# A change to a kernel

A Trainium2 kernel in raw Bass. Each change is traced through the code before it is run; then its result is given, and at the end why.

## The inputs

From the reference program:

~~~python
D_MODEL = 1024
BATCH = 1
SEQ = 512
DEPTH = 2
CHUNK = 64
HEAD_DIM = 64
ATT_HEADS = 6
ATT_WIDTH = ATT_HEADS * HEAD_DIM
ATT_LEFT_CHUNKS = 8
ATT_BAND = (ATT_LEFT_CHUNKS + 1) * CHUNK
REL_CLIP = 128
CONV_WIDTH = D_MODEL // 4
CONV_KERNEL = 31
RET_HEADS = 6
RET_WIDTH = RET_HEADS * HEAD_DIM
D_MIX = ATT_WIDTH + CONV_WIDTH + RET_WIDTH
D_IN = 3 * ATT_WIDTH + 2 * CONV_WIDTH + 4 * RET_WIDTH
SPLITS = (ATT_WIDTH, 2 * ATT_WIDTH, 3 * ATT_WIDTH,
          3 * ATT_WIDTH + 2 * CONV_WIDTH,
          3 * ATT_WIDTH + 2 * CONV_WIDTH + RET_WIDTH,
          3 * ATT_WIDTH + 2 * CONV_WIDTH + 2 * RET_WIDTH,
          3 * ATT_WIDTH + 2 * CONV_WIDTH + 3 * RET_WIDTH)
D_FF = 4 * D_MODEL
ROPE_BASE = 10000.0
EPS = 1e-6
NEG_INF = -1e30
DEPTH_2 = 1
N_HEADS = 8
V_DIM = 2 * HEAD_DIM
ROPE_THETA = 10000.0
Q_BLOCK = 128
SSM_GROUP = 16
SSM_GROUPS = 32
SSM_WIDTH = SSM_GROUP * SSM_GROUPS
SSM_STATE = 64
DT_MIN = 0.001
DT_MAX = 0.1
D_FF_2 = 2816
CONV_WIDTH_2 = 3
def setup_inputs(seed=0):
    out = dict(first_inputs(seed))
    for name, value in second_inputs(seed + 1).items():
        if name != "x":
            out[name + "_2"] = value
    return out
def setup_inputs(seed=0):
    import zlib
    import numpy as np
    out = dict(_drawn_inputs(seed))
    spreads = {}
    factors = {'norm_mlp_pre': 2.988,
     'norm_mlp_post': 3.139,
     'conv_ln_g': 3.327,
     'conv_ln_b': 3.584,
     'norm1_gain_2': 8.0,
     'q_norm_gain_2': 8.0,
     'k_norm_gain_2': 8.0,
     'lambda_q1_2': 8.0,
     'lambda_k1_2': 8.0,
     'lambda_q2_2': 64.0,
     'lambda_k2_2': 64.0,
     'subln_gain_2': 28.855,
     'ssm_a_re_2': 64.0,
     'ssm_a_im_2': 64.0,
     'ssm_log_dt_2': 64.0,
     'ssm_b_re_2': 64.0,
     'ssm_b_im_2': 64.0,
     'ssm_c_re_2': 64.0,
     'ssm_c_im_2': 64.0,
     'b_glu_2': 36.384,
     'norm2_gain_2': 7.668,
     'conv_b_2': 7.76}
    for name, (base, spread) in spreads.items():
        noise = np.random.default_rng([zlib.crc32(name.encode()), seed]).standard_normal(out[name].shape)
        drawn = base * np.exp(spread * noise) if base else spread * noise
        out[name] = __import__('jax').numpy.asarray(drawn.astype(out[name].dtype))
    for name, factor in factors.items():
        out[name] = (out[name] * factor).astype(out[name].dtype)
    return out
~~~

## The kernel

This version passes the check below. Parts that the changes do not touch are left out, as marked.

~~~python
import itertools
from contextlib import ExitStack
import numpy as np
import concourse.bass as bass
from concourse import mybir
ALU = mybir.AluOpType
ACT = mybir.ActivationFunctionType
AX_X = mybir.AxisListType.X
F32 = mybir.dt.float32
F32R = mybir.dt.float32r
P = 128
T = 512
NT = T // P
D = 1024
KD = D // P
EPS = 1e-6
DEPTH = 2
HD = 64
# ... lines 19 to 26 left out
UNIT = 2048
# ... lines 28 to 32 left out
N_UP2 = D_FF_2 // G2
# ... lines 34 to 47 left out
for _name, _w in (("g0", KD), ("g2", KD), ("qg", 1), ("kg", 1), ("subln", 1), ("a_re", NS), ("a_im", NS),
                  ("log_dt", NS), ("d", 4), ("b_glu", 4), ("conv", N_UP2 * 16)):
# ... lines 50 to 52 left out
IN_GROUPS = [("cu", 3 * W3, 2 * CW, 4), ("aq", 0, W3, 3), ("ak", W3, W3, 3), ("av", 2 * W3, W3, 0),
# ... lines 54 to 69 left out
U_SECOND = 2 * (1 + 4 + 2 + 2 + 2 + 2 + 2) + 1 + 2 + 3 * N_UP2
# ... lines 71 to 104 left out
def apart(eng, sem, value, seen):
    eng.wait_ge(sem, value)
    eng.sem_inc(seen, 1)
# ... lines 108 to 124 left out
    passes(eng, c, (n - 3) // 2, per, body)
    body((n - 3) // 2)
    down(n - 1, 0)
def mlp_steps(eng, c, step, last):
    passes(eng, c, N_UP - 2, PER_STEP, step)
    last()
def half_slot(w, n):
    return w[n // 2][:, n % 2 * SW * 2:(n % 2 + 1) * SW * 2].rearrange("p (k n) -> p k n", k=2)
def quarter(raw, n):
    return raw[:].rearrange("p (k n) -> p k n", k=2)[:, :, n * SW:(n + 1) * SW]
def build(nc, a, out):
    with ExitStack() as ctx:
        m = memory(nc)
        m.bank = [ctx.enter_context(nc.psum_tensor(f"bank{i}", [P, T], F32)) for i in range(4)]
        m.quad = ctx.enter_context(nc.psum_tensor("bank4", [P, 4, T], F32))
        m.bank += [m.quad[:, i, :] for i in range(4)]
        m.x_park = nc.dram_tensor("x_park", (P, NT * D), F32, kind="Internal").ap()
        m.bias_table = nc.dram_tensor("bias_table", (DEPTH, 6, P * N_BIAS), F32, kind="Internal").ap()
        s = {name: ctx.enter_context(nc.semaphore(name)) for name in SEMAPHORES}
        block = ctx.enter_context(nc.Block())
        @block.sync
        def _(sp):
            loads(sp, a, m, s, out)
        @block.gpsimd
        def _(pool):
            low_parts(pool, m, s)
        @block.tensor
        def _(pe):
            products(pe, m, s)
        @block.scalar
        def _(act):
            functions(act, a, m, s)
        @block.vector
        def _(dve):
            arithmetic(dve, m, s)
SEMAPHORES = [
    "x_loaded0", "x_loaded1", "x_loaded2", "x_loaded3", "x_loaded4", "x_loaded5", "x_loaded6", "x_loaded7",
    "stored",
    "const_loaded", "tmul_loaded", "cmat_loaded",
    "f_clear",
    "d_loaded0", "d_loaded1", "hid_ready", "h_sum", "t_made", "q_lo", "p_hi",
    "table_made",
    "layer_loaded",
    "rope_loaded", "decay_loaded",
    "eps_loaded",
    "bias_loaded",
    "table_loaded",
    "x_parked", "x_back",
    "taps_clear", "u_ready", "spread", "kernel_made", "glu_done",
    "arena_free",
    "w_loaded0", "w_loaded1",
    "w_hi",
    "split_ready",
    "slot_seen", "scores_seen",
    "half_done",
    "squares_made", "squares_added", "rstd",
    "post_squared", "post_summed", "post_rooted", "diag_made",
    "act_hi", "act_lo",
    "x_new", "f_done",
    "x_kept",
    "lo_piece",
    "eps_row",
    "gate_sig", "in_ready", "in_scaled",
    "conv_step",
    "act_step", "dve_step",
    "table_scaled",
    "rotated", "swapped0", "swapped1",
    "probs", "probs_scaled",
    "rough_root",
    "centred", "squared", "normed", "silu",
    "h_hi", "h_lo",
    "param_act", "param_dve",
    "trig_ready",
    "craw_loaded", "ctab_made",
    "turned",
    "pool_step",
    "skip_added",
    "gate_ready",
    "probs_turned", "att_turned",
    "state_ready",
# ... lines 205 to 211 stand in the diff
    "result_ready",
] + [f"full{i}" for i in range(8)] + [f"free{i}" for i in range(8)]
class Memory:
    pass
def memory(nc):
    top = [nc.sbuf_base]
    def put(name, shape, dt=F32, at=None):
        size = 4 * int(np.prod(shape[1:]))
        if at is None:
            at = (top[0] + 63) // 64 * 64
            top[0] = at + size
        assert at + size <= nc.sbuf_usable_end, (name, at + size, nc.sbuf_usable_end)
        return nc.alloc_sbuf_tensor_at(name, shape, dt, offset=at)
    m = Memory()
    m.act_hi = put("act_hi", [P, KD, T], F32R)
    m.act_lo = put("act_lo", [P, KD, T], F32R)
    m.w_hi = [put(f"w_hi{i}", [P, UNIT], F32R) for i in range(2)]
    m.w_lo = [put(f"w_lo{i}", [P, UNIT], F32R) for i in range(2)]
    arena = (top[0] + 63) // 64 * 64
    top[0] = arena + ARENA_KB * 1024
    m.x = put("x", [P, KD, T])
    x_at = top[0] - 4 * NT * D
    m.raw = [put(f"raw{i}", [P, UNIT]) for i in range(2)]
    m.cmat = put("cmat", [P, 5, P])
    m.ident, m.avg256, m.blk64, m.avg128, m.rot = (m.cmat[:, i, :] for i in range(5))
    m.rope = put("rope", [P, 2, T])
    m.cos, m.sin = m.rope[:, 0, :], m.rope[:, 1, :]
    m.lcol = put("lcol", [P, N_LC])
    m.q_scale = put("q_scale", [P, 2, 8, NT], at=top[0] - 4 * N_LC)
    m.scol = put("scol", [P, N_SC])
    m.kcol = put("kcol", [P, 3])
    m.eps, m.half_pi, m.per_d = (m.kcol[:, i:i + 1] for i in range(3))
    m.small = put("small", [P, 56])
    m.tmul = put("tmul", [P, TURN_A + TURN_B])
    m.std, m.rstd_post, m.rstd = m.small[:, 0:4], m.small[:, 4:8], m.small[:, 8:12]
    m.nmax, m.rowsum, m.rcp = m.small[:, 12:16], m.small[:, 16:20], m.small[:, 20:24]
    m.lam = m.small[:, 24:32]
    m.eps_col = m.small[:, 32:36]
    m.half_sums, m.post_sum, m.post_std = m.small[:, 40:48], m.small[:, 48:52], m.small[:, 52:56]
    m.par = put("par", [P, N_PAR, NS])
    m.rrow = put("rrow", [P, T])
    m.sin_t, m.cos_t = (put(f"turn_table{i}", [P, NS, TURN_A + TURN_B]) for i in range(2))
    top[0] = (top[0] + 63) // 64 * 64
    m.gate = put("gate", [P, 4, T])
    late_at = top[0]
    top[0] += 4 * 4 * T
    assert top[0] <= nc.sbuf_usable_end, top[0]
    def ar(name, shape, kb, dt=F32):
        assert kb * 1024 + 4 * int(np.prod(shape[1:])) <= ARENA_KB * 1024, name
        return put(name, shape, dt, at=arena + int(kb * 1024))
    m.squares = [ar(f"squares{i}", [P, T], 4 + 2 * i) for i in range(4)]
    m.sums = ar("sums", [P, T], 12)
    m.diag = ar("diag", [P, NT, P], 30)
    m.unused = ar("unused", [P, T], 28)
    m.f = ar("f", [P, KD, T], 40)
    m.qT = ar("qT", [P, B3, T], 0)
    m.kT = ar("kT", [P, B3, T], 6)
    m.v = ar("v", [P, NT, W3], 12)
    m.rqT = ar("rqT", [P, B3, T], 18)
    m.rkT = ar("rkT", [P, B3, T], 24)
    m.rv = ar("rv", [P, NT, W3], 30)
    m.gT = ar("gT", [P, B3, T], 36)
    m.decay = ar("decay", [P, 6, T], 42)
    m.btab = ar("btab", [P, 6, T], 54)
    m.ypad = ar("ypad", [P, CB, TAPS - 1 + T], 66)
    m.conv = ar("conv", [P, CB, T], 70.5)
    m.sig = ar("sig", [P, 2, T], 74.5)
    m.pr = ar("pr", [P, 4, T], 78.5)
    m.pt = ar("pt", [P, 3, T], 86.5)
    m.h_hi = [ar(f"h_hi{i}", [P, 4, T], 16 * i, F32R) for i in range(2)]
    m.h_lo = [ar(f"h_lo{i}", [P, 4, T], 8 + 16 * i, F32R) for i in range(2)]
    m.q_hi = ar("q_hi", [P, 7, 2, T // 2], 0, F32R)
    m.q_lo = ar("q_lo", [P, 7, 2, T // 2], 14, F32R)
    m.w_sum = [ar(f"w_sum{i}", [P, 2, SW], 58 + 4 * i) for i in range(4)]
    m.l_hi = [ar(f"l_hi{i}", [P, T], 58 + 4 * i, F32R) for i in range(4)]
    m.l_lo = [ar(f"l_lo{i}", [P, T], 60 + 4 * i, F32R) for i in range(4)]
    m.act2 = ar("act2", [P, 4, T], 74)
    m.h_sum = ar("h_sum", [P, 2, T // 2], 82)
    m.both_first = ar("both_first", [P, T], 56)
    m.hid = ar("hid", [P, 4, T], 72)
    m.hid2 = ar("hid2", [P, 2, T], 80)
    m.q2 = ar("q2", [P, KD, T], 0)
    m.k2 = ar("k2", [P, KD, T], 16)
    m.a_hi = ar("a_hi", [P, KD, T], 16, F32R)
    m.a_lo = ar("a_lo", [P, KD, T], 0, F32R)
    m.lam4 = ar("lam4", [P, 4, HD], 64)
# ... lines 298 to 315 left out
    m.partner = [ar(f"partner{i}", [P, T], 68 + 2 * i) for i in range(2)]
# ... lines 317 to 331 left out
def loads(sp, a, m, s, out):
# ... lines 333 to 338 left out
    def load(*parts, loaded="w_loaded"):
# ... lines 340 to 342 left out
        for to, of in parts:
            sp.dma_start(to(m.raw[slot]), of).then_inc(s[f"{loaded}{slot}"], 16)
        if beside:
            beside.pop(0)()
    def into(k, width, lo=0, n=None):
        return lambda r: r[:, 0:k * width].rearrange("p (k n) -> p k n", k=k)[:, :, lo:lo + (n or width)]
# ... lines 349 to 353 left out
    def layer(l):
# ... lines 355 to 362 left out
        for g, (_, c0, n, _) in enumerate(IN_GROUPS):
# ... lines 364 to 390 left out
    for to, of in ((m.b_pow[:, 0], a["bmat"]), (m.braw[:], a["braw"]), (m.rope[:], a["rope2"]),
                   (m.lam4[:].rearrange("p r d -> p (r d)"), a["lam4"].to_broadcast([P, 4 * HD]))):
        sp.dma_start(to, of).then_inc(s["table_loaded"], 16)
# ... lines 394 to 408 left out
    def up(g, _):
        for r in range(0, D, KU * P):
            load(*[(into(KU, GROUP, i * G2, G2), rows(a["w_up_2"], 0, r, KU, g * G2 + i * D_FF_2, G2)) for i in range(2)])
    def down(g, _):
        load(*[(into(2, D, i * GROUP, GROUP), rows(a["w_down_2"], 0, g * G2, 2, i * GROUP, GROUP)) for i in range(2)])
    mlp_order(sp, c, up, down, N_UP2, PER_PASS_2)
# ... lines 415 to 418 left out
def low_parts(pool, m, s):
    c = Counts()
    unit = [0]
    pool.sem_inc(s["split_ready"], 2)
# ... lines 423 to 440 left out
    def factor_lo(n, of):
        pool.wait_ge(s["w_hi"], c.up("w_hi"))
        pool.tensor_tensor(half_slot(m.w_lo, n), of, half_slot(m.w_hi, n).bitcast(F32), ALU.subtract).then_inc(s["q_lo"], 1)
        c.up("q_lo")
    def raw_free():
        pool.wait_ge(s["q_lo"], c.at("q_lo"))
        pool.sem_inc(s["split_ready"], 1)
    def mlp_step(beside=(), last=False):
# ... lines 449 to 462 left out
        lo()
        next(iter(beside), None)
    def lo(n=UNIT):
        slot = unit[0] % 2
        unit[0] += 1
        pool.wait_ge(s["w_hi"], c.up("w_hi"))
        pool.tensor_tensor(m.w_lo[slot][:, 0:n], m.raw[slot][:, 0:n], m.w_hi[slot][:, 0:n].bitcast(F32),
                           ALU.subtract).then_inc(s["split_ready"], 1)
    def pair(_):
        lo()
        lo()
# ... lines 474 to 486 left out
    def pre_norm(beside=()):
        lo()
# ... lines 489 to 501 left out
    def output_tables():
# ... lines 503 to 508 left out
        link(pool.tensor_tensor(c_re, re, wide(C_RE), ALU.mult))
        link(pool.tensor_tensor(t, im, wide(C_IM), ALU.mult))
        yield
        link(pool.tensor_tensor(c_re, c_re, t, ALU.subtract))
        link(pool.tensor_tensor(c_mi, im, wide(C_RE), ALU.mult))
        yield
        link(pool.tensor_tensor(t, re, wide(C_IM), ALU.mult))
        link(pool.tensor_tensor(c_mi, c_mi, t, ALU.add))
        yield
        link(pool.tensor_tensor(c_mi, m.zero[:].rearrange("p (n o) -> p n o", o=1).to_broadcast([P, NS, 32]), c_mi, ALU.subtract))
        for j in range(SUB):
            to_re, to_mi = (m.ctab[i][:, j + 1] if j < SUB - 1 else m.ctab_end[i][:] for i in range(2))
            yield
            link(pool.tensor_tensor(to_re, c_re, wide(POW_RE + j), ALU.mult))
            link(pool.tensor_tensor(t, c_mi, wide(POW_IM + j), ALU.mult))
            yield
            link(pool.tensor_tensor(to_re, to_re, t, ALU.add))
            link(pool.tensor_tensor(to_mi, c_mi, wide(POW_RE + j), ALU.mult))
            yield
            link(pool.tensor_tensor(t, c_re, wide(POW_IM + j), ALU.mult))
            link(pool.tensor_tensor(to_mi, to_mi, t, ALU.subtract))
        pool.sem_inc(s["ctab_made"], 1)
    def turns(b):
        shape = [P, 4, TURN_A, TURN_B]
        wide = lambda x: x[:].rearrange("p (s a b) -> p s a b", s=4, a=TURN_A)
        sin, cos, both = wide(m.sin_n[b]), wide(m.cos_n[b]), wide(m.both if b else m.both_first)
        of = slice(4 * b, 4 * b + 4)
        (sa, sb), (ca, cb) = ((x[:, of, 0:TURN_A].rearrange("p s (a o) -> p s a o", o=1).to_broadcast(shape),
                               x[:, of, TURN_A:].rearrange("p s (o b) -> p s o b", o=1).to_broadcast(shape)) for x in (m.sin_t, m.cos_t))
        if b == 0:
            pool.wait_ge(s["trig_ready"], 2)
        if b == 3:
            pool.wait_ge(s["x_parked"], 16)
        pool.tensor_tensor(sin, sa, cb, ALU.mult)
        link(pool.tensor_tensor(both, ca, sb, ALU.mult))
        yield
        link(pool.tensor_tensor(sin, sin, both, ALU.add))
        pool.tensor_tensor(cos, ca, cb, ALU.mult)
        yield
        link(pool.tensor_tensor(both, sa, sb, ALU.mult))
        link(pool.tensor_tensor(cos, cos, both, ALU.subtract))
        pool.sem_inc(s["turned"], 1)
    def whole(steps):
        for _ in steps:
            pass
    def layer(l):
        widths = [KU * n for _, _, n, _ in IN_GROUPS for _ in range(2)]
        for i, n in enumerate(widths[3:]):
            lo(n)
            if i == 2:
                scale_rows(m.qT[:])
            if i == 4:
                scale_rows(m.kT[:])
        lo()
        scale_rows(m.gT[:])
        tables = itertools.chain(output_tables(), turns(0)) if l == DEPTH - 1 else iter(())
        for steps in (0, 2, 2, 4):
            lo()
            for _ in range(steps):
                next(tables, None)
        pre_norm(tables)
        lo_quarters(4)
        lo()
        next(tables, None)
        if l < DEPTH - 1:
            mlp_steps(pool, c, lambda g: mlp_step(), lambda: mlp_step(last=True))
        else:
            for g in range(N_UP - 1):
                mlp_step(tables, g == N_UP - 2)
            whole(tables)
        lo_pieces()
        pre_norm()
        lo()
    lo_pieces()
    add_squares(1, 2)
    lo()
    add_squares(3, 4, 5, 6)
    lo()
    for l in range(DEPTH):
        layer(l)
# ... lines 589 to 603 stand in the diff
    add_squares(1, 2, 3)
    lo()
    add_squares(4, 5, 6)
    lo()
    left = 3 * N_UP2 - 3
    for _ in range(left % 2):
        lo()
    passes(pool, c, left // 2, PER_PAIR, pair)
def products(pe, m, s):
    c = Counts()
    bank = m.bank
    unit = [0]
    between = []
    for i in range(8):
        pe.sem_inc(s[f"free{i}"], 1)
    c.up("split_ready", 2)
    def fill(b):
        pe.wait_ge(s[f"free{b}"], c.up(f"free{b}"))
    def emptied(*banks):
        for b in banks:
            pe.wait_ge(s[f"free{b}"], c.at(f"free{b}") + 1)
    def next_unit():
        pe.wait_ge(s["split_ready"], c.up("split_ready"))
        unit[0] += 1
        return (unit[0] - 1) % 2
    def accumulate(b, o, pairs, first, last, end):
        steps = [(k, i) for k in pairs for i in range(3)]
        if first:
            fill(b)
        for n, ((lh, ll, rh, rl), i) in enumerate(steps):
            mm = pe.matmul(o, ll if i == 2 else lh, rl if i == 1 else rh,
                           start=first and n == 0, stop=last and n == len(steps) - 1)
        if last:
            mm.then_inc(s[f"full{b}"], 1)
        elif end:
            mm.then_inc(s["half_done"], 1)
        if between:
            between.pop(0)()
    def weights(slot, ku, n):
        return tuple(w[slot][:, 0:ku * n].rearrange("p (k n) -> p k n", k=ku) for w in (m.w_hi, m.w_lo))
    def parts_ready():
        pe.wait_ge(s["act_lo"], c.up("act_lo", KU))
    def feature_major(nb, units=2, n=GROUP, first_bank=0, ah=m.act_hi, al=m.act_lo, ku=KU, parts=1, first=None, ready=None, skip=0, to=None):
        to = to or range(first_bank, first_bank + nb)
        for u in range(skip, units):
            if ready:
                ready()
            uh, ul = first if first and u == 0 else (ah, al)
            wh, wl = weights(next_unit(), ku, n * parts)
            for part in range(parts):
                for b in range(nb):
                    cols = slice(part * n + b * P, part * n + (b + 1) * P)
                    accumulate(to[b], bank[to[b]][:],
                               [(wh[:, k, cols], wl[:, k, cols], uh[:, u * ku + k, :], ul[:, u * ku + k, :]) for k in range(ku)],
                               u == 0, u == units - 1, b == nb - 1)
    def token_major(n, to=(0, 1, 2, 3), skip=0):
        for u in range(skip, 2):
            wh, wl = weights(next_unit(), KU, n)
            for t in range(NT):
                tt = slice(t * P, (t + 1) * P)
                accumulate(to[t], bank[to[t]][:, 0:n], [(m.act_hi[:, u * KU + k, tt], m.act_lo[:, u * KU + k, tt], wh[:, k, :], wl[:, k, :])
                                                for k in range(KU)], u == 0, u == 1, t == NT - 1)
    def out_piece(b, wh, wl):
        tt = slice(b * P, (b + 1) * P)
        accumulate(b, bank[b][:], [(m.act_hi[:, k, tt], m.act_lo[:, k, tt], wh[:, k, :], wl[:, k, :]) for k in range(KU)],
                   True, False, b == 3)
    def mean_columns(b):
        fill(b)
        pe.wait_ge(s["squares_added"], c.up("squares_added", KD - 2))
        pe.wait_ge(s["squares_made"], c.up("squares_made", KD))
        for t in range(NT):
            for part, x in enumerate((m.sums, m.squares[(KD - 1) % 4])):
                mm = pe.matmul(bank[b][:, t:t + 1], x[:, t * P:(t + 1) * P], m.per_d, start=(part == 0), stop=(part == 1))
        mm.then_inc(s[f"full{b}"], 1)
    def spread_rows(b, column):
        fill(b)
        pe.wait_ge(s["cmat_loaded"], 16)
        pe.wait_ge(s["rstd"], c.up("rstd"))
        for t in range(NT):
            mm = pe.matmul(bank[b][:, t * P:(t + 1) * P], column[:, t:t + 1].to_broadcast([P, P]), m.ident, start=True, stop=True)
# ... lines 684 to 700 left out
    def busy(n):
        emptied(1)
        for _ in range(n):
# ... lines 704 to 736 left out
    def head(h):
        return slice(HD * (h % 2), HD * (h % 2) + HD)
    def retention():
        for i in range(RETENTION_STEPS):
            if LAG <= i < PAIR_STEPS + LAG:
# ... lines 742 to 746 left out
                for comp in range(2):
                    h = 2 * p + comp
                    mm = pe.matmul(bank[b][head(h), j * P:T], m.rv[:, j, h * HD:(h + 1) * HD], m.pr[:, 2 * (i % 2) + comp, 0:T - j * P],
# ... lines 750 to 763 left out
    def attention(i):
# ... lines 765 to 774 left out
        if valued(i) is not None:
# ... lines 776 to 780 left out
            for kc in range(t + 1):
                for comp in range(2):
                    h = 2 * p + comp
                    mm = pe.matmul(bank[7][head(h), t * P:(t + 1) * P], m.v[:, kc, h * HD:(h + 1) * HD],
# ... lines 785 to 843 left out
    def last_down():
        def tile(i, u, k):
            t, half = divmod(i, 2)
            cols, tt = slice(half * SW, (half + 1) * SW), slice(t * P, (t + 1) * P)
# ... lines 848 to 870 left out
    def layer(l):
# ... lines 872 to 884 left out
        between.extend([lambda g=g, steps=steps: slot(g, steps) for g, _, _, steps, _ in attention_slots()])
        for name, _, n, nb in IN_GROUPS:
# ... lines 887 to 906 left out
    for _ in range(BUSY[2]):
# ... lines 908 to 976 left out
    def k_mean(j):
# ... lines 978 to 982 left out
        pe.matmul(bank[7][:], m.e_mean[0:HD, :], m.e_parts[0:HD, :], start=False, stop=True).then_inc(s["full7"], 1)
    def hook(p):
# ... lines 985 to 991 left out
        for n in jobs_at(p, ROWS_AT):
            q_rows(n)
        for n in jobs_at(p, COLUMNS_AT):
            q_columns(n)
        for j in jobs_at(p, K_AT):
# ... lines 997 to 1015 left out
    def gate_piece(n):
        blk, half = gate_part(n)
# ... lines 1018 to 1021 left out
        accumulate(blk % 2, bank[blk % 2][:], [(wh[:, k, cols], wl[:, k, cols], m.act_hi[:, k, :], m.act_lo[:, k, :])
                                               for k in range(half * KU, (half + 1) * KU)], half == 0, half == 1, False)
# ... lines 1024 to 1027 left out
    pe.wait_ge(s["q_ready"], c.up("q_ready", 2 * KD))
    n_steps = N_HEADS * NT
    for i in range(n_steps + 4):
        if i < n_steps:
            h, t = divmod(i, NT)
            for comp in range(2):
                half = slice(HD * comp, HD * comp + HD)
                one(4 + comp, m.q2[half, h, t * P:(t + 1) * P], m.k2[half, h, 0:(t + 1) * P], bank[4 + comp][:, 0:(t + 1) * P])
# ... lines 1036 to 1070 left out
    mlp_order(pe, c, up, down, N_UP2, PER_PASS_2)
# ... lines 1072 to 1077 left out
TURN_BANKS, O_MEAN = (6, 3), (2,) * (N_HEADS - 1) + (5,)
ATT_STEPS = N_HEADS * NT + 9
GATE_STEPS = [*range(28), 29, 31, 33, 34]
def gate_part(n):
    unit, part = divmod(n, 4)
    within, half = divmod(part, 2) if n < 28 else (part % 2, part // 2)
    return 2 * unit + within, half
# ... lines 1085 to 1094 left out
def attention_slots():
    slots, p = [], 0
    for g, (_, _, _, nb) in list(enumerate(IN_GROUPS))[4:]:
# ... lines 1098 to 1142 left out
PARTNER_AT = (6, 7, 10, 11, 14, 15, 18, 19, 21, 23, 24, 26, 29, 34, 36, 40)
ROTATE_AT = (8, 9, 12, 13, 16, 17, 20, 21)
def jobs_at(p, at):
    return [n for n, q in enumerate(at) if q == p]
# ... lines 1147 to 1158 left out
def state_step(p):
    return [(block, steps.index(p)) for block, steps in enumerate(STATES_AT) if p in steps]
def functions(act, a, m, s):
# ... lines 1162 to 1184 left out
    def hi(done=None, n=UNIT, dmas=1):
# ... lines 1186 to 1188 left out
        if done == "half":
# ... lines 1190 to 1219 left out
    def post_root(lo, hi):
        act.wait_ge(s["post_summed"], c.up("post_summed"))
        act.activation(m.post_std[:, lo:hi], m.post_sum[:, lo:hi], ACT.Sqrt, scale=1.0 / D, bias=m.eps).then_inc(s["post_rooted"], 1)
# ... lines 1223 to 1236 left out
    def block(k, of, gain):
        copy_hi(m.act_hi[:, k, :], of, scale=gain(k))
    def keep(k):
# ... lines 1240 to 1243 left out
        act.sem_inc(s[f"free{b}"], 1)
        square(k, m.x[:, k, :])
    def pre_norm(gain, next_unit):
        for k in range(KD):
            act.wait_ge(s["x_new"], c.up("x_new"))
            block(k, bank[NEW_POST[k % 4]][:], gain)
# ... lines 1250 to 1257 left out
    def first_norm(gain):
# ... lines 1259 to 1280 left out
        hi("half")
# ... lines 1282 to 1287 left out
    def copy_hi(to, of, name="act_hi", **kw):
        act.activation(to, of, ACT.Copy, **kw).then_inc(s[name], 1)
        c.up(name)
    def empty(name, b):
# ... lines 1292 to 1296 left out
        else:
            evac(to, {"aq": m.qT, "ak": m.kT, "rq": m.rqT, "rk": m.rkT, "rg": m.gT}[name][:, b, :], scale=-1.0 if name == "aq" else 1.0)
            if name in ("aq", "ak", "rg") and b == B3 - 1:
                freed(to)
                act.sem_inc(s["in_ready"], 1)
# ... lines 1302 to 1321 left out
    def attention(i):
        if attended(i) is not None:
            evac(7, m.qT[:, attended(i), :])
        if turned(i):
# ... lines 1326 to 1329 left out
            act.sem_inc(s["free6"], 1)
# ... lines 1331 to 1372 left out
    def swap_halves(n):
        x, half = (m.rqT[:, n, :] if n < B3 else m.rkT[:, n - B3, :]), HD // 2
        if n >= 2:
            act.wait_ge(s["rotated"], c.at("rotated") + n - 1)
        for r in range(0, P, half):
            of = r + half if r % HD == 0 else r - half
            act.dma_start(m.sig[r:r + half, n % 2, :], x[of:of + half, :]).then_inc(s[f"swapped{n % 2}"], 16)
        if n == 2 * B3 - 1:
            c.up("rotated", 2 * B3)
    def layer(l):
        widths = [KU * n for _, _, n, _ in IN_GROUPS] + [UNIT]
# ... lines 1384 to 1389 left out
        hi("half", widths[2])
        for g in range(1, 4):
            if g > 1:
                hi(None, widths[g])
                hi("half", widths[g + 1])
            name, _, _, nb = IN_GROUPS[g]
# ... lines 1396 to 1398 left out
        for g, b, done, steps, turn in attention_slots():
            if b == 0:
                hi("half" if done else None, widths[g + 1 if done else g])
# ... lines 1402 to 1410 left out
        for g in range(D // GROUP):
            if g:
                hi()
            hi("half")
# ... lines 1415 to 1430 left out
        def clear(half):
            act.activation(m.f[:, 4 * half:4 * half + 4, :].rearrange("p k t -> p (k t)"),
# ... lines 1433 to 1444 left out
        def factor_hi(n, of, made="w_hi"):
            act.activation(half_slot(m.w_hi, n), of, ACT.Copy).then_inc(s[made], 1)
        def h_part(p, of):
            act.activation(m.q_hi[:, p], of, ACT.Copy).then_inc(s["h_hi"], 1)
        def step(last=False):
# ... lines 1450 to 1453 left out
            for p, of in ((3, m.h_sum[:]), (4, x(0, 1)), (2, x(0, 0)), (5, x(1, 0))):
                act.wait_ge(s["h_sum"], c.up("h_sum"))
                h_part(p, of)
# ... lines 1457 to 1461 left out
            factor_hi(1, quarter(m.raw[1], 0), "p_hi")
            use(0, 1, 2, 3)
            act.wait_ge(s["full3"], c.at("full3"))
            act.wait_ge(s["t_made"], c.up("t_made", 4))
            factor_hi(2, m.w_sum[0][:])
            factor_hi(3, m.w_sum[1][:])
            for b in range(4):
                squares(b)
            used = {b: c.at(f"full{b}") for b in (5, 7)}
            done = lambda b, n: act.wait_ge(s[f"full{b}"], used[b] + n)
            done(5, 1)
            factor_hi(0, m.w_sum[2][:])
            done(7, 1)
            factor_hi(1, quarter(m.raw[1], 1))
            done(5, 2)
            factor_hi(2, m.w_sum[3][:])
            c.up("q_lo", 7)
            c.up("h_hi", 7)
            if last:
                act.wait_ge(s["hid_ready"], c.at("hid_ready") + 4)
                for b in range(2):
                    last_part(b)
            name = "d_loaded" if last else "w_loaded"
            act.wait_ge(s[f"{name}0"], c.up(f"{name}0", 16))
            done(5, 3)
            half_hi(0, 0)
            if last:
                last_part(2)
            done(7, 3)
            half_hi(0, 1)
            if last:
                last_part(3)
            act.wait_ge(s[f"{name}1"], c.up(f"{name}1", 16))
            done(5, 4)
            act.activation(m.w_hi[1][:], m.raw[1][:], ACT.Copy).then_inc(s["w_hi"], 1)
            use(4, 5, 6, 7, 4, 5, 6, 7, 4, 5, 6, 7, 4, 5)
        def last_part(b):
            act.wait_ge(s["q_lo"], c.at("q_lo") - (4, 3, 2, 0)[b])
            act.activation(m.l_hi[b][:], m.act2[:, b, :], ACT.Copy).then_inc(s["h_hi"], 1)
        use(0, 1, 2, 3)
        act.wait_ge(s["full3"], c.at("full3"))
        hi()
        for b in range(4):
            squares(b)
        clear(1)
        mlp_steps(act, c, lambda g: step(), lambda: step(last=True))
        c.up("hid_ready", 4)
        c.up("h_hi", 4)
        use(0, 1, 2, 3, 4, 5, 6, 7)
        hi("half")
        for i in range(8):
            act.wait_ge(s["f_done"], c.up("f_done"))
            post_square(i, m.f[:, 4 * (i % 2) + i // 2, :], 4 * (i % 2) + i // 2)
            if i == 4:
                post_root(0, 2)
        post_root(2, 4)
        pre_norm(gain("g_next"), lambda: hi("half"))
    act.wait_ge(s["eps_loaded"], 16)
    act.wait_ge(s["const_loaded"], 16)
    rates()
    first_norm(gain("g0", m.scol, SC))
    layers(act, c, layer)
    use(0, 1, 2, 4, 5)
    full(3)
    hi()
    full(7)
    act.activation(m.e_mean[0:HD, :], m.avg128[0:HD, :], ACT.Copy, scale=2.0 / HD)
    act.activation(m.e_parts[0:HD, :], bank[7][0:HD, :], ACT.Copy).then_inc(s["eps_row"], 1)
    act.preload_act_table_set(LN_EXP)
    def block_of(j):
        return (m.q2 if j < KD else m.k2)[:, j % KD, :]
    def block_out(b, j):
        full(b)
        if j >= KD + 4:
            act.wait_ge(s["q_normed"], j - KD - 3)
        elif j >= 4:
            act.wait_ge(s["q_columns"], j // 4)
        if j == KD - 1:
            act.wait_ge(s["turned"], 4)
        act.activation(m.q_square[j % 4][:], bank[b][:], ACT.Square).then_inc(s["q_squared"], 1)
# ... lines 1542 to 1554 stand in the diff
        link(act.activation(root, m.q_mean[:], ACT.Ln))
        link(act.activation(root, root, ACT.Exp, scale=-0.5))
        act.activation(power, root, ACT.Square).then_inc(s["rough_root"], 1)
    def jobs(p):
        for n in jobs_at(p, ROWS_AT):
            evac(7, m.q_rows[:])
        for j in jobs_at(p, K_AT):
            if j >= 2:
                act.wait_ge(s["q_ready"], KD + j - 1)
# ... lines 1564 to 1571 stand in the diff
            column_root()
    def short_response():
        act.wait_ge(s["taps_clear"], 1)
        full(6)
        for q in range(4):
            strip = slice(32 * q, 32 * q + 32)
            ins = act.activation(m.taps[strip, :, :, strip].rearrange("p d b c -> p b d c"),
                                 bank[6][strip, :].rearrange("p (b d c) -> p b d c", b=4, d=SUB), ACT.Copy)
            ins.then_inc(s["kernel_made"], 1)
        act.wait_ge(s["kernel_made"], 4)
        act.sem_inc(s["free6"], 1)
    for p in range(32):
        if p and p % 4 == 0:
            hi("half" if p // 4 % 2 else None)
        if p == 2:
            act.wait_ge(s["lam_ready"], 1)
            act.activation(m.lam[:, 2:4], m.lam[:, 0:2], ACT.Exp).then_inc(s["lam_exp"], 1)
        if p % 8 >= 4:
            b = p % 4
            g = p // 8
            block_out(b, 4 * g + b)
        if p == SHORT_AT:
            short_response()
        if p in SUMS_IN_AT:
            use(*QUAD)
        if p in SUMS_OUT_AT:
            use(6)
        jobs(p)
    def v2_out(g, t):
        evac(V2_BANKS[g][t], m.v2[:, t, g * GROUP:(g + 1) * GROUP], scale=m.rstd[:, t:t + 1])
    hi()
    for p in range(V2_AT[0], PROJ_AT + 9):
        if p in SUMS_OUT_AT:
            use(6)
        if p == GELU_AT:
            for q in range(4):
                act.wait_ge(s["skip_added"], q + 1)
                link(act.activation(m.uT[:, q, :], m.uT[:, q, :], ACT.Gelu_apprx_tanh), "gelu")
            for b in range(4):
                copy_hi(in_chunks(m.u_hi[:, b, :]), in_time(m.uT[:, b, :]), "h_hi")
            act.preload_act_table_set(LN_EXP)
        for g in range(2):
            if 5 <= p - V2_AT[g] < 9:
                v2_out(g, p - V2_AT[g] - 5)
            if p == V2_AT[g] + 4:
                hi("half")
            if p == V2_AT[g] + 8:
                hi()
        if p == GLU_AT + 4:
            for b, of in enumerate(GLU_BANKS):
                evac(of, m.gate[:, b, :], ACT.Sigmoid, bias=m.scol[:, SC["b_glu"] + b:SC["b_glu"] + b + 1])
            act.preload_act_table_set(LN_EXP)
            hi()
            for b in range(4):
                act.wait_ge(s["glu_ready"], c.up("glu_ready"))
                copy_hi(in_chunks(m.g_hi[:, b, :]), in_time(m.uT[:, b, :]), "h_hi")
        if p > PROJ_AT:
            at = p - PROJ_AT - 1
            evac(PROJ_BANKS[at % 4], m.ssm[:, at, :])
            if at == 3:
                hi()
        jobs(p)
    act.wait_ge(s["q_ready"], 2 * KD)
    def gate_sigmoid(g):
        freed(0)
        freed(1)
        for b in range(4):
            gate = m.gates[:, 4 * g + b, :] if g < 2 else m.gate[:, b, :]
            act.activation(gate, gate, ACT.Sigmoid).then_inc(s["gate_ready"], 1)
    n_steps = N_HEADS * NT
    for i in range(ATT_STEPS):
        for blk in gates_done(i):
            use(blk % 2)
        if i == n_steps + 3:
            hi(1)
        if i < n_steps:
            if i % 4 == 1:
                hi(1 if i > 4 else None)
            n = (i % NT + 1) * P
            for comp in range(2):
# ... lines 1652 to 1657 left out
        if 3 <= i < n_steps + 3:
            n = ((i - 3) % NT + 1) * P
            of = TURN_BANKS[i % 2]
            full(of)
            link(act.activation(m.pt2[(i - 3) % 2][:, 0:n], bank[of][:, 0:n], ACT.Copy), "probs_turned")
            act.sem_inc(s[f"free{of}"], 1)
# ... lines 1664 to 1666 left out
        if 4 <= i < n_steps + 4 and (i - 4) % NT == NT - 1:
# ... lines 1668 to 1672 left out
            act.activation(m.q2[:, h, :], bank[7][:], ACT.Copy).then_inc(s["free7"], 1)
        if meant(i) is not None:
            inverse_root(O_MEAN[meant(i)], m.o_root[:], m.o_square[:])
        if halved(i) is not None:
            h = halved(i)
            act.wait_ge(s["o_normed"], h + 1)
            copy_hi(m.a_hi[:, h, :], m.q2[:, h, :])
# ... lines 1680 to 1682 left out
    for g in range(2):
        if g:
            hi(3)
        hi("half")
# ... lines 1687 to 1694 left out
    hi("half")
    use(0, 1, 2, 3)
    hi(3)
    hi("half", dmas=2)
    use(4, 5, 6, 7)
    for k in range(KD):
        act.wait_ge(s["x_new"], c.up("x_new"))
        block(k, bank[k][:], gain("g2", m.scol, SC))
# ... lines 1703 to 1707 left out
    hi("half", dmas=2)
# ... lines 1709 to 1711 left out
    def up(g, i):
        if not isinstance(g, int) or g:
            hi("half", dmas=2)
# ... lines 1715 to 1732 left out
    def down(g, i):
        use(4, 5, 6, 7)
        use(4, 5, 6, 7)
        if not isinstance(g, int) or g < N_UP2 - 2:
            hi(7, dmas=2)
    mlp_order(act, c, up, down, N_UP2, PER_PASS_2)
def arithmetic(dve, m, s):
# ... lines 1740 to 1764 left out
    def split(k, of, gain):
        wait("act_hi")
        dve.scalar_tensor_tensor(m.act_lo[:, k, :], of, gain(k), m.act_hi[:, k, :].bitcast(F32), ALU.mult, ALU.subtract
                                 ).then_inc(s["act_lo"], 1)
        c.up("act_lo")
    def post_diag(lo, hi, squared):
        n = hi - lo
        wait("post_squared", squared)
        dve.tensor_tensor(m.post_sum[:, lo:hi], m.half_sums[:, lo:hi], m.half_sums[:, NT + lo:NT + hi], ALU.add).then_inc(s["post_summed"], 1)
        wait("post_rooted")
        link(dve.reciprocal(m.rstd_post[:, lo:hi], m.post_std[:, lo:hi]))
        dve.wait_ge(s["cmat_loaded"], 16)
        dve.tensor_tensor(m.diag[:, lo:hi, :], m.ident.rearrange("p (o n) -> p o n", o=1).to_broadcast([P, n, P]),
                          m.rstd_post[:, lo:hi].rearrange("p (t o) -> p t o", o=1).to_broadcast([P, n, P]), ALU.mult
# ... lines 1779 to 1840 left out
    def centre(t):
        full(t)
        sums, rstd = m.small[:, 24:24 + 6], m.rstd[:, t:t + 1]
        heads = bank[t][:, 0:W3].rearrange("p (h e) -> p h e", e=HD)
        link(dve.tensor_reduce(sums, heads, AX_X, ALU.add))
        link(dve.tensor_scalar(sums, sums, rstd, -1.0 / HD, ALU.mult, ALU.mult))
        dve.scalar_tensor_tensor(m.rv[:, t, :].rearrange("p (h e) -> p h e", e=HD), heads, rstd,
                                 sums.rearrange("p (h e) -> p h e", e=1).to_broadcast([P, 6, HD]), ALU.mult, ALU.add).then_inc(s[f"free{t}"], 1)
# ... lines 1849 to 1878 left out
    def low(to, of, hi_part, ready, name):
        wait(ready)
        dve.tensor_tensor(to, of, hi_part.bitcast(F32), ALU.subtract).then_inc(s[name], 1)
# ... lines 1882 to 1938 left out
    def turn_angles():
# ... lines 1940 to 1944 left out
        whole, rest, rounded = (x[:] for x in m.turn)
        step(dve.tensor_tensor(whole, per_state(PH), times, ALU.mult))
        step(dve.tensor_scalar(rounded, whole, ROUND, None, ALU.add))
        step(dve.scalar_tensor_tensor(whole, rounded, ROUND, whole, ALU.subtract, ALU.subtract))
        step(dve.tensor_tensor(rest, per_state(PL), times, ALU.mult))
        step(dve.tensor_tensor(rest, rest, whole, ALU.subtract))
# ... lines 1951 to 1985 left out
    def layer(l):
# ... lines 1987 to 1999 left out
        for name, _, _, _ in IN_GROUPS[1:4]:
# ... lines 2001 to 2003 left out
        link(dve.memset(m.btab[0:HD, :, T - HD:T], MASKED), "table_scaled")
# ... lines 2005 to 2031 left out
        def h_low(p, of):
            low(m.q_lo[:, p], of, m.q_hi[:, p], "h_hi", "h_lo")
        def h_factors():
# ... lines 2035 to 2043 left out
            for p, of in ((3, m.h_sum[:]), (4, x(0, 1)), (2, x(0, 0)), (5, x(1, 0)), (6, x(1, 1))):
                h_low(p, of)
# ... lines 2046 to 2082 left out
        for i in range(8):
# ... lines 2084 to 2088 left out
            dve.sem_inc(s["f_done"], 1)
# ... lines 2090 to 2093 left out
        dve.sem_inc(s["arena_free"], 1)
# ... lines 2095 to 2102 left out
    dve.sem_inc(s["arena_free"], 1)
# ... lines 2104 to 2107 left out
    for b in range(4):
# ... lines 2109 to 2112 left out
        dve.sem_inc(s["u_ready"], 1)
    use(7)
    lo_rows = slice(HD // 2, HD)
# ... lines 2116 to 2118 left out
    dve.sem_inc(s["eps_row"], 1)
    dve.wait_ge(s["table_loaded"], 4 * 16)
    link(dve.tensor_scalar(m.lam[:, 6:7], m.scol[:, SC["qg"]:SC["qg"] + 1], -1.0, None, ALU.mult))
    for i in range(2):
        ins = dve.tensor_tensor_reduce(m.lam4[:, 2 * i, :], m.lam4[:, 2 * i, :], m.lam4[:, 2 * i + 1, :], 1.0, 0.0,
                                       ALU.mult, ALU.add, m.lam[:, i:i + 1])
        if i:
            ins.then_inc(s["lam_ready"], 1)
# ... lines 2127 to 2141 left out
    dve.sem_inc(s["free4"], 1)
    dve.sem_inc(s["free5"], 1)
# ... lines 2144 to 2147 left out
    def states(blk, stage):
        w0, w1, w2, w3 = (x[:] for x in m.w)
        sin, cos = m.sin_n[blk][:], m.cos_n[blk][:]
        if stage == 0:
# ... lines 2152 to 2161 left out
            for b in QUAD:
                dve.sem_inc(s[f"free{b}"], 1)
# ... lines 2164 to 2182 left out
    def skip(q):
# ... lines 2184 to 2187 left out
        dve.sem_inc(s["skip_added"], 1)
    def q_columns(n):
# ... lines 2190 to 2194 left out
        dve.sem_inc(s["q_columns"], 1)
# ... lines 2196 to 2202 left out
    def rotate(j):
        x, partner = (m.q2 if j < KD else m.k2)[:, j % KD, :], m.partner[j % 2][:]
        wait(f"partner{j % 2}", 4 * 16)
        dve.tensor_tensor(partner, partner, m.sin, ALU.mult).then_inc(s["dve_step"], 1)
        c.up("dve_step")
        link(dve.tensor_tensor(x, x, m.cos, ALU.mult))
        link(dve.tensor_tensor(x, x, partner, ALU.add), "q_ready" if j < KD else "dve_step")
    def k_block(j):
        root, x = m.q_root[j % 2][:], m.k2[:, j, :]
        use(7)
        refine(7, root, m.q_square[j % 4][:], eps=0.0)
        dve.sem_inc(s["q_normed"], 1)
        rotate(KD + j)
        link(dve.scalar_tensor_tensor(x, x, -0.5, root, ALU.mult, ALU.mult), "q_ready")
    def jobs(p):
        for j in jobs_at(p, ROTATE_AT):
# ... lines 2219 to 2221 left out
        for j in jobs_at(p, K_AT):
            k_block(j)
    for p in range(32):
# ... lines 2225 to 2230 left out
        for n in jobs_at(p, COLUMNS_OUT_AT):
            use(7)
            q_columns(n)
        for block, stage in state_step(p):
            states(block, stage)
        jobs(p)
    for p in range(V2_AT[0], PROJ_AT + 8):
# ... lines 2238 to 2245 left out
        if p == GLU_AT + 4:
            for b, of in enumerate(GLU_BANKS):
                use(of)
                freed(of)
# ... lines 2250 to 2254 left out
            dve.sem_inc(s["glu_done"], 1)
# ... lines 2256 to 2259 left out
    dve.wait_ge(s["lam_exp"], 1)
# ... lines 2261 to 2267 left out
    for i in range(ATT_STEPS):
# ... lines 2269 to 2296 left out
        if normed(i) is not None:
# ... lines 2298 to 2300 left out
            link(dve.scalar_tensor_tensor(m.q2[:, h, :], m.q2[:, h, :], m.lam[:, 5:6], m.o_root[:], ALU.mult, ALU.mult), "o_normed")
        if halved(i) is not None:
            h = halved(i)
            low(m.a_lo[:, h, :], m.q2[:, h, :], m.a_hi[:, h, :], "act_hi", "act_lo")
# ... lines 2305 to 2326 left out
    def split_bank(k):
# ... lines 2328 to 2330 left out
        dve.sem_inc(s[f"free{k}"], 1)
# ... lines 2332 to 2349 left out
        before = not isinstance(g, int) or g
# ... lines 2351 to 2371 left out
    def down(g, i):
        if isinstance(g, int) and g == N_UP2 - 1:
            for k in range(KD):
                add_to_x(4 + k % 4, k)
                dve.sem_inc(s["result_ready"], 1)
    mlp_order(dve, c, up, down, N_UP2, PER_PASS_2)
def constants():
# ... lines 2379 to 2381 left out
    for i in range(P):
        if i % HD < HD // 2:
            rot[i + HD // 2, i] = -1.0
        else:
            rot[i - HD // 2, i] = 1.0
    blk = np.kron(np.eye(P // HD), np.full((HD, HD), 1.0 / HD))
    cmat = np.stack([eye, np.full((P, P), 1.0 / CW), blk, np.full((P, P), 1.0 / P), rot], 1).astype(f)
    pos = np.arange(T, dtype=f)
    half = HD // 2
    def table(inv):
        ang = (pos[None, :] * inv.astype(f)[:, None]).astype(f).astype(np.float64)
        full = np.tile(ang, (P // half, 1))
        return np.stack([np.cos(full), np.sin(full)], 1).astype(f)
    rope1 = table((f(1.0) / (f(10000.0) ** np.linspace(0.0, 1.0, half, dtype=f))))
    rope1[np.arange(P) % HD < half, 1] *= f(-1.0)
    rope2 = table((f(1.0) / (f(10000.0) ** (np.arange(0, HD, 2, dtype=f) / f(HD)))))
    rope2[np.arange(P) % HD < half, 1] *= f(-1.0)
    log_g = np.log1p(-(2.0 ** (-5.0 - np.arange(6))))
    diff = np.arange(T)[None, :] - np.arange(P)[:, None]
    decay = np.where(diff[:, None, :] >= 0, np.exp(np.maximum(diff, 0)[:, None, :] * log_g[None, :, None]), 0.0) * HD ** -0.5
# ... lines 2402 to 2405 left out
def layout(i):
# ... lines 2407 to 2422 left out
    conv = conv.reshape(4, 2, N_UP2, 2, P)
    conv = conv.transpose(4, 2, 1, 3, 0).reshape(P, N_UP2 * 16)
    out["scol"] = np.concatenate([cols(g["norm_mix_pre"][0], KD), cols(g["norm2_gain_2"][0], KD),
                                  np.tile(g["q_norm_gain_2"][0], 2)[:, None], np.tile(g["k_norm_gain_2"][0], 2)[:, None],
                                  g["subln_gain_2"][0][:, None], states(g["ssm_a_re_2"][0]), states(g["ssm_a_im_2"][0]),
                                  states(np.repeat(g["ssm_log_dt_2"][0][:, None], HD, 1)), cols(g["ssm_d_2"].reshape(-1), 4),
                                  cols(g["b_glu_2"][0], 4), conv], 1)
    bmat = np.zeros((4, 32, 2, 4, 2, HD), np.float32)
    craw = np.zeros((2, HD, 2, NS, 2, 16), np.float32)
    braw = np.zeros((2, HD, 2, NS, 2, 16), np.float32)
    for part, name in enumerate(("re", "im")):
        b = g[f"ssm_b_{name}_2"][0].reshape(4, 4, 2, HD, 16)
        cc = g[f"ssm_c_{name}_2"][0].reshape(NS, 2, 16, HD)
        for q in range(2):
            bmat[:, 16 * q:16 * q + 16, part, :, q, :] = b[:, :, q].transpose(1, 3, 0, 2)
            craw[q, :, part, :, q, :] = cc[:, q].transpose(2, 0, 1)
            braw[q, :, part, :, q, :] = g[f"ssm_b_{name}_2"][0].reshape(NS, 2, HD, 16)[:, q].transpose(1, 0, 2)
# ... lines 2440 to 2442 left out
    out["lam4"] = np.concatenate([g[f"lambda_{n}_2"] for n in ("q1", "k1", "q2", "k2")], 1)
# ... lines 2444 to 2454 left out
~~~

## The check

Each version is built for the chip and then run in the instruction-level simulator with its race detector on. The run must end, and the outputs must be finite and agree with the reference within bounds. A version can fail by a data race, a semaphore race, a deadlock, NaN or inf, wrong values, a read of memory that it has not written, or a refusal by the build. The simulator fills memory that was never written with NaN and refuses most reads of bytes that still belong to an earlier tile.

## Change 1, to the kernel above

~~~diff
--- before.py
+++ after.py
@@ -205,7 +205,7 @@
     "gelu",
     "glu_ready",
     "q_squared", "q_columns", "q_normed", "q_ready", "partner0", "partner1",
-    "lam_exp", "lam_ready",
+    "q_made", "lam_exp", "lam_ready",
     "o_squared", "o_normed",
     "up_scaled", "tap0", "silu2", "h32",
     "added",
@@ -589,15 +589,24 @@
     lo()
     pool.wait_ge(s["arena_free"], DEPTH + 1)
     pool.memset(m.taps[:], 0.0).then_inc(s["taps_clear"], 1)
+    def fetch_partner(j):
+        pool.wait_ge(s["q_made"], j + 1)
+        if j >= 2:
+            pool.wait_ge(s["q_ready"], j - 1)
+        block = (m.q2 if j < KD else m.k2)[:, j % KD, :]
+        half = HD // 2
+        for r in range(0, P, half):
+            of = r + half if r % HD == 0 else r - half
+            pool.dma_start(m.partner[j % 2][r:r + half, :], block[of:of + half, :]).then_inc(s[f"partner{j % 2}"], 16)
     whole(turns(1))
-    lo()
-    whole(turns(2))
-    lo()
-    whole(turns(3))
-    for _ in range(4):
-        lo()
-    lo()
-    left = U_SECOND - 3 * N_UP2 + 1 - 3 - 8
+    for p in range(4, 44):
+        if p % 4 == 0:
+            lo()
+        for j in jobs_at(p, PARTNER_AT):
+            fetch_partner(j)
+        if p in (7, 11):
+            whole(turns(2 if p == 7 else 3))
+    left = U_SECOND - 3 * N_UP2 + 1 - 3 - 8 - 3
     for _ in range(left % 2):
         lo()
     passes(pool, c, left // 2, PER_PAIR, pair)
@@ -1542,13 +1551,7 @@
         gain = m.lam[:, 6:7] if j < KD else m.scol[:, SC["kg"]:SC["kg"] + 1]
         act.activation(block_of(j), bank[b][:], ACT.Copy, scale=gain).then_inc(s[f"free{b}"], 1)
         freed(b)
-    def fetch_partner(j):
-        if j >= 2:
-            act.wait_ge(s["q_ready"], j - 1)
-        half = HD // 2
-        for r in range(0, P, half):
-            of = r + half if r % HD == 0 else r - half
-            act.dma_start(m.partner[j % 2][r:r + half, :], block_of(j)[of:of + half, :]).then_inc(s[f"partner{j % 2}"], 16)
+        act.sem_inc(s["q_made"], 1)
     def column_root():
         root, power = m.q_scale[:], m.q_power[:]
         act.wait_ge(s["q_columns"], 2)
@@ -1564,8 +1567,6 @@
             else:
                 act.wait_ge(s["q_columns"], 3)
             inverse_root(7, m.q_root[j % 2][:], m.q_square[j % 4][:], eps=0.0)
-        for j in jobs_at(p, PARTNER_AT):
-            fetch_partner(j)
         for n in jobs_at(p, COLUMNS_AT):
             use(7)
         if p == COLUMN_ROOT_AT:
~~~

### Trace

1. The diff by hunk.
 - Semaphore list: adds `q_made`.
 - Pool: adds `fetch_partner`, four DMAs per block into `m.partner[j % 2]`. `lo()` moves into `for p in range(4, 44)`, `turns(2)` and `turns(3)` run at p = 7 and 11, and `left` drops by 3.
 - ACT `block_out`: adds `act.sem_inc(s["q_made"], 1)` and loses `fetch_partner`.
 - ACT `jobs`: loses the `PARTNER_AT` calls, and with them the waits `q_ready >= j - 1`.

2. Units. The old Pool code did 1 + 1 + 4 + 1 = 7 `lo()` before `left`. The new loop calls `lo()` at p = 4, 8, ..., 40, which is 10. `left` is lower by 3, so the total is equal. With `U_SECOND - 3*N_UP2` = 2*15 + 1 + 2 = 33, the old `left` was 34 - 11 = 23 (one single, 11 pairs); the new one is 20 (no single, 10 pairs). A pair covers both slots, so starting parity does not disturb `unit[0] % 2`. Every `lo()` here has the default width, as before.

3. Which unit does Pool's p = 4 `lo()` serve? Pool's layer begins with `widths[3:]`, so three units are already lowered at a layer's entry, the last being the trailing `lo()`. ACT reaches `hi("half", widths[2])` as that third unit at its layer's entry; after the layers its counterpart is the plain `hi()`. Pool's p = 4 matches ACT's `hi` at p = 4. The correspondence holds at 8, ..., 28, then 32 pairs with the `hi()` before the V2 loop.

4. Block availability. `block_out` runs at `p % 8 >= 4`: blocks 0 to 3 at p = 4 to 7, 4 to 7 at 12 to 15, 8 to 11 at 20 to 23, 12 to 15 at 28 to 31. Does Pool ever await a block that needs a later `lo()`?
 - j = 0 at p = 6 needs block 0, whose second unit is lowered before p = 4.
 - j = 4 at p = 14 needs the unit of p = 8.
 - j = 8 at p = 21 needs p = 16, and block 8 is made at ACT's p = 20.
 - j = 12 at p = 29 needs p = 24; j = 15 at p = 40 needs nothing later.
 In each case Pool has already issued that `lo()`.

5. The other wait, `q_ready >= j - 1`. `rotate(j)` raises `q_ready` once for j < 8; for keys its last link goes to `dve_step` and `k_block` raises `q_ready` once at its end. So `q_ready >= j - 1` means blocks 0 to j - 2 are finished.
 - j = 2 at p = 10 needs rotate(0), at DVE p = 8.
 - j = 3 at p = 11 needs rotate(1), at p = 9.
 - j = 9 at p = 23 needs rotate(7), at p = 21.
 - j = 10 at p = 24 needs `k_block(0)`. `K_AT` is not printed, but the old ACT stream stopped at the same p for the same count, having issued only the `hi` units up to that p. PE could then use no unit beyond those that Pool has now lowered. The feeding of PE is no tighter than before.

6. Do the delayed turns close a cycle? ACT's block 7 (p = 15) waits `turned >= 4`. That needs `turns(3)`, at Pool p = 11, behind fetch 3, which needs `q_made` 4 (ACT p = 7) and `q_ready` 2 (DVE p = 9). ACT at p = 7 and DVE at p = 9 do not need block 7. `turns(3)` also waits `x_parked`; as before it follows exactly two new `lo()`, so SP's loads are no less advanced. DVE's `states` reads `sin_n[blk]`, and the `STATES_AT` lines are left out. A cycle could come from state block 3 starting before rotate(1) at p = 9, or from block 2 gating ACT's blocks 0 and 1; no printed line shows either. This remains a residual risk.

7. Is the block really written when the DMA reads it? `activation(...).then_inc(free{b})`, then `freed(b)`, then `sem_inc(q_made)`. A bare sequencer increment is not completion, as the Trainium skill's PSUM page warns of increments on a nop. Here `freed(b)` stands between, the same form used before `in_ready`; its body is left out, but the old DMA on ACT relied on it to order the same bytes. Only ACT raises `q_made`, in block order, so `>= j + 1` has one meaning.

8. Reuse of `m.partner[j % 2]`. Fetch 2 overwrites buffer 0 after `q_ready >= 1`, which follows both the `partner * sin` product and the final add of rotate(0). Fetch 15 writes buffer 1 after `q_ready >= 14`, so block 13 is done. In-place rotation of block j waits all 64 increments of its partner semaphore, so it cannot change rows under the DMA. Two fetches are never in flight on one semaphore: fetch j + 2 issues only after DVE has passed the wait for j. The four DMAs write disjoint 32-partition strips: r = 0 reads 32, r = 32 reads 0, 64 reads 96, 96 reads 64.

9. Legality. The DMA page allows plain F32 SBUF to SBUF copies on the Pool queue; there is no cast or PSUM operand. All increments to `partner0` and `partner1` now come from one issuer. The one extra semaphore leaves the list under the 256 on the core, of which some are reserved.

10. The removed ACT waits. ACT may now run ahead of the rotations. Its reuse of `q_square` is held by `q_columns >= j // 4` and `q_normed >= j - KD - 3`, and `q_root` by `q_ready >= KD + j - 1`. `q2` and `k2` blocks are distinct. The attention phase still has `act.wait_ge(s["q_ready"], 2 * KD)`. Between p = 40 and that wait, K jobs still require up to 14. Could `k2` writes from p = 20 hit bytes that DVE `states` still reads? Those placements are left out; the printed guards are `turned >= 4`, `q_columns >= 2` and, from block 12 on, `q_normed >= j - KD - 3`, and nothing visible exposes an overlap.

11. Weighing. Unit counts, block order and partner reuse all close. The riskiest new access is Pool's DMA read of a fresh block, closed by `pool.wait_ge(s["q_made"], j + 1)` behind `freed(b)`. The unseen `STATES_AT` and arena placements keep a deadlock or a race possible. The forecast is that the version passes.

Verdict before the run: it passes the check (chance of passing: 77 in 100).

### Result

The version passed the check. It also gave the right result on a Trainium2 chip.

## Why change 1 passed

A near version deadlocked:

~~~text
DeadlockException: Deadlock detected!
simulate(): machine quiescent with 6 timeline(s) still parked — deadlock:
  The program has branches, so an instruction said to be still to come may never run.
  Core 0: PL is stuck at I-1511 (TensorTensor, kernel.py:469): w_hi (Sem137) is 228 and must be >= 229. Everything found on this core that adds to it has run; ACT I-11588 (Activation, kernel.py:1202) is the last in program order.
  Core 0: SP is stuck at I-15021 (EventSemaphore, just after kernel.py:417): barrier_Pool_Activation_PE_DVE_SP_release (Sem97) is 0 and must be >= 1. PL I-15024 (EventSemaphore) would add 4, but comes 6 instructions after I-1511, where PL is stuck.
[cut]
~~~

From that version to this one:

~~~diff
--- before.py
+++ after.py
@@ -607,5 +607,5 @@
         if p in (7, 11):
             whole(turns(2 if p == 7 else 3))
-    left = U_SECOND - 3 * N_UP2 + 1 - 3 - 8 - 2
+    left = U_SECOND - 3 * N_UP2 + 1 - 3 - 8 - 3
     for _ in range(left % 2):
         lo()
~~~

The easiest place to break is Pool's count of weight units. Each `lo()` consumes one `w_hi` increment that ACT must supply. The old stretch called `lo()` 1 + 1 + 4 + 1 = 7 times, then `left` = 33 + 1 - 3 - 8 = 23 more, 30 in all. The new loop calls it at p = 4, 8, ..., 40, 10 times, so `left = U_SECOND - 3 * N_UP2 + 1 - 3 - 8 - 3` must be 20, and it is.

The near version ended in `- 2`, giving 21 and a total of 31. Its message fits: Pool is stuck on a TensorTensor with `w_hi` 228 where 229 is needed, and every increment found has run. The surplus of one is a code count, and the message shows exactly one missing increment.

The moved DMAs are ordered by `pool.wait_ge(s["q_made"], j + 1)`, raised in `block_out` after `freed(b)`, and by `q_ready >= j - 1` for reuse of `m.partner[j % 2]`. The rule is the code's own: a consumer must not wait for more than its producer's increments. The pass settles the race question for the simulator; the stated chip run gave the right result.

The trace in hindsight. The forecast was right. Step 2 decided it: 7 + 23 = 10 + 20. Steps 4, 5 and 8 close the fetch waits and buffer reuse. Step 3 is false in its identification: ACT's `widths` holds one entry per group and Pool's holds two, so ACT's `hi("half", widths[2])` is the first unit of group 2, the fifth of the layer, and not the third. The `lo()` before Pool's wait on `arena_free` is the fourth unit and pairs with ACT's plain `hi()` before the p loop, so Pool's `lo()` at p = 4 is the fifth and pairs with ACT's `hi` at p = 4, as step 3 says. The totals of step 2 do not depend on this pairing. The `lo()` at 36 and the one at 40, ahead of fetch 15, rest on the left-out `V2_AT`. Step 6 leaned on the unprinted `STATES_AT`, step 7 on the unprinted `freed` body, step 10 on the unprinted arena placements. The result settles these doubts for this version: no cycle and no reported race.

To carry over. When a loop that consumes units is restructured, add the calls made inside it to the remaining count and compare the total with the producer's; then check that every wait moved to another engine has its increments placed after the write completes.
